# A change to a kernel

A Trainium2 kernel in raw Bass. Each change is traced through the code before it is run; then its result is given, and at the end why.

## The inputs

From the reference program:

~~~python
D_MODEL = 1024
BATCH = 1
SEQ = 256
DEPTH = 2
N_CONV_LAYERS = DEPTH // 2
N_ATTN_LAYERS = DEPTH - N_CONV_LAYERS
N_HEADS = 8
HEAD_DIM = D_MODEL // (2 * N_HEADS)
V_HEAD_DIM = 2 * HEAD_DIM
CONV_WIDTH = 31
FFN_CONV_WIDTH = 3
D_FF = ((8 * D_MODEL // 3 + 255) // 256) * 256
N_BUCKETS = 32
MAX_DISTANCE = 128
MAX_EXACT = N_BUCKETS // 2
Q_BLOCK = 128
EPS = 1e-6
N_MIXERS = 2
CHUNK = 64
RMS_EPS = 1e-6
RWKV_HEAD = 64
RWKV_HEADS = D_MODEL // RWKV_HEAD
DECAY_LORA = max(32, int(round(1.8 * D_MODEL ** 0.5 / 32)) * 32)
A_LORA = max(32, int(round(1.8 * D_MODEL ** 0.5 / 32)) * 32)
GATE_LORA = max(32, int(round(0.6 * D_MODEL ** 0.8 / 32)) * 32)
GN_EPS = 64e-5
N_SHIFT_MIX = 6
SGU_BLOCK = 128
D_SGU = D_MODEL
SGU_GROUPS = 8
SGU_GROUP_DIM = D_SGU // SGU_GROUPS
LN_EPS = 1e-5
D_FF_2 = -(-8 * D_MODEL // (3 * 256)) * 256
N_A = (DEPTH + 1) // N_MIXERS + (0 if N_MIXERS == 2 else 0)
N_B = DEPTH // N_MIXERS
_drawn_inputs = setup_inputs
def setup_inputs(seed=0):
    out = dict(first_inputs(seed))
    for name, value in second_inputs(seed + 1).items():
        if name != "x":
            out[name + "_2"] = value
    return out
def setup_inputs(seed=0):
    import zlib
    import numpy as np
    out = dict(_drawn_inputs(seed))
    spreads = {}
    factors = {'cm_b1': 2.966, 'rwkv_gn_b_2': 3.584, 'sgu_b_in_2': 4.847, 'sgu_ln_b_2': 8.0}
    for name, (base, spread) in spreads.items():
        noise = np.random.default_rng([zlib.crc32(name.encode()), seed]).standard_normal(out[name].shape)
        drawn = base * np.exp(spread * noise) if base else spread * noise
        out[name] = __import__('jax').numpy.asarray(drawn.astype(out[name].dtype))
    for name, factor in factors.items():
        out[name] = (out[name] * factor).astype(out[name].dtype)
    return out
~~~

## The kernel

This version passes the check below. Parts that the changes do not touch are left out, as marked.

~~~python
from contextlib import ExitStack
import math
import numpy as np
import concourse.bass as bass
from concourse import mybir
F32 = mybir.dt.float32
F32R = mybir.dt.float32r
ALU = mybir.AluOpType
ACT = mybir.ActivationFunctionType
AX_X = mybir.AxisListType.X
ds = bass.ds
P = 128
D = 1024
T = 256
DC = D // P
# ... lines 16 to 28 left out
RH = 16
# ... lines 30 to 84 left out
PARAMS = [
# ... lines 86 to 88 left out
    ("norm_g2", 64), ("mix", 48), ("w0", 8), ("a0", 8), ("k_k", 8), ("k_a", 8), ("r_k", 8),
# ... lines 90 to 145 left out
def program(nc, w8, w11, wmod, par, con, xin, relb, crow, lora_in, lora_out, sgu_ws, sgu_bs, out):
    scratch = nc.dram_tensor("rel_bias_rows", (HEADS, 384), F32, kind="Internal").ap()
    with ExitStack() as ctx:
        used = {}
        def S(name):
            if name not in used:
                used[name] = ctx.enter_context(nc.semaphore(name))
            return used[name]
# ... lines 154 to 248 left out
        K_ = at(6, "K_", [P, DC, T])
# ... lines 250 to 256 left out
        KK = at(13, "KK", [P, DC, T])
# ... lines 258 to 263 left out
        kk_tok, gn_root, gn_tok = inv[:, 1, 0:2 * RH], root[:, 0, 0:2 * RH], products[:, 0:2 * RH]
# ... lines 265 to 293 left out
        ps01, ps23, ps45 = (ctx.enter_context(nc.psum_tensor(n, [P, 1024], F32)) for n in ("ps01", "ps23", "ps45"))
        PS = [x[:, 512 * n:512 * (n + 1)] for x in (ps01, ps23, ps45) for n in range(2)]
# ... lines 296 to 299 left out
        def col(name, n=0):
            return par_sb[:, COL[name] + n:COL[name] + n + 1]
# ... lines 302 to 372 left out
        def wait(eng, sem, value):
            if isinstance(value, int) and value <= 0:
                return
            eng.wait_ge(sem, value)
# ... lines 377 to 409 left out
        def _(sp):
            sp.dma_start(cond[0:1], crow).then_inc(S("c_landed"), 16)
            def load_mod(m, s):
                wait(sp, mod_done, slot_free(m, s) if isinstance(m, int) else m)
# ... lines 414 to 418 left out
            def load_unit(name, i, r):
                kt = TILES[name]
                src = w8 if kt == KT else w11
                wait(sp, lo_made, START[name] - 3 + r + 4 * i)
# ... lines 423 to 498 left out
        def _(pe):
# ... lines 500 to 509 left out
            def to_waves(c):
                pe.wait_ge(S("dft_lo"), u_lo(c))
                wait(pe, S("spectrum_made"), c)
# ... lines 513 to 524 left out
            def from_waves(c):
                pe.wait_ge(S("dft_lo"), p_lo(c))
                wait(pe, S("cv_ready"), c)
# ... lines 528 to 544 left out
            def filter_waves():
# ... lines 546 to 554 left out
                for c in range(DC):
                    wait(pe, S("dft_hi"), c if c >= 2 else 0)
# ... lines 557 to 561 left out
            def two_units(name, oh, ol, fresh, after_chunk, beside):
                start = START[name]
                for r in range(2):
                    pe.wait_ge(lo_made, start + r + 1)
                    if not fresh:
                        wait(pe, evac_done, start + r - 3)
# ... lines 568 to 582 left out
            def layer(name, oh, ol, between=None, peel_first=False, fresh=False, after_chunk=None, beside=0, amid=None,
# ... lines 584 to 586 left out
                def body(i, last):
# ... lines 588 to 593 left out
                    for r in range(2 if both else 0, SLOTS):
# ... lines 595 to 598 left out
                        if not (fresh and isinstance(i, int) and i == 0):
                            wait(pe, evac_done, u - 3)
# ... lines 601 to 734 left out
            def scores(n):
# ... lines 736 to 739 left out
                wait(pe, S("att_exp"), 2 * n - 2)
# ... lines 741 to 748 left out
            def turn_probs(m):
                pe.wait_ge(S("att_probs"), m + 1)
                wait(pe, S("aT_copied"), m)
# ... lines 752 to 759 left out
            def weigh_values(m):
                pe.wait_ge(S("v_copied"), 2 * (m // 2) + 2)
                pe.wait_ge(S("aT_copied"), m + 1)
                wait(pe, S("o_copied"), m)
# ... lines 764 to 783 left out
            def attend(s):
                if s % 2 == 0 and s >= 6:
                    wait(pe, S("o_copied"), s - 3)
# ... lines 787 to 798 left out
            for u in range(DC):
# ... lines 800 to 802 left out
                wait(pe, S("v_copied"), 2 * u - 2)
# ... lines 804 to 842 left out
            spread_inverse(("x", 3), 1)
            keep_busy(3, 7)
            layer("ffn1_up", OH, OL, together=True)
            out_layer("ffn1_down", GH, GL, 3, 6)
            norm(4, 7)
            keep_busy(1, 7)
            spread_inverse(("x", 4), 1)
            keep_busy(12, 7)
            def half_sums(src, c, tb):
                return pe.matmul(PS[4][:, RH * tb + 2 * c:RH * tb + 2 * c + 2], src[:, tb * P:(tb + 1) * P], heads_ones[:, 0:P:RN],
                                 start=True, stop=True)
            def spread_halves(dst, by_token, c):
                for tb in range(2):
                    for b in range(2):
                        one = by_token[:, RH * tb + 2 * c + b:RH * tb + 2 * c + b + 1]
                        ins = pe.matmul(dst[RN * b:RN * (b + 1), tb * P:(tb + 1) * P], one.to_broadcast([P, RN]), ident,
                                        start=True, stop=True)
                return ins
            def kk_sum(c):
                pe.wait_ge(S("kksq_ready"), c + 1)
                half_sums((root, inv)[c % 2][:, 0], c, 0)
                half_sums((root, inv)[c % 2][:, 0], c, 1).then_inc(S("kk_summed"), 1)
            def kk_sums(i, r):
                if 4 * i + r >= 2:
                    kk_sum(4 * i + r - 2)
            layer("rw_k", OH, OL, kk_sums, beside=P, together=True)
            pe.wait_ge(S("late_landed"), 96)
            pe.wait_ge(evac_done, START["rw_k"] + 6)
            kk_sum(DC - 2)
            for k in range(DC):
                for j in range(2):
                    pe.wait_ge(S("xs_ready"), DC * j + k + 1)
                    ins = pe.matmul(PS[j][LORA * j:LORA * (j + 1), 0:T], l1[:, k, LORA * j:LORA * (j + 1)], xs[j][:, k],
                                    start=(k == 0), stop=(k == DC - 1))
                    if k == DC - 1:
                        ins.then_inc(S("lora1_done"), 1)
            kk_sum(DC - 1)
            pe.wait_ge(evac_done, START["rw_r"])
            def gate_first(chunks):
                for k in chunks:
                    pe.wait_ge(S("xs_ready"), 2 * DC + k + 1)
                    ins = pe.matmul(PS[2][:, 0:T], l1[:, k, 2 * LORA:2 * LORA + P], xs[2][:, k], start=(k == 0), stop=(k == DC - 1))
                    if k == DC - 1:
                        ins.then_inc(S("lora1_done"), 1)
            def gate_rest():
                for k in range(DC):
                    rows = slice(REST * (k % 4), REST * (k % 4 + 1))
                    ins = pe.matmul(PS[3][rows, 0:T], l1[:, k, 2 * LORA + P:2 * LORA + P + REST], xs[2][:, k],
                                    start=(k < 4), stop=(k >= 4))
                ins.then_inc(S("lora1_done"), 1)
            def second_factors(c):
                for b in range(2):
                    rows = slice(LORA * b, LORA * (b + 1))
                    if 2 <= c < DC - 1:
                        pe.wait_ge(S("lora2_used"), 2 * (c - 2) + b + 1)
                    elif c == DC - 1:
                        pe.wait_ge(S("lora1_used"), 3)
                    else:
                        pe.wait_ge(S("lora1_used"), b + 1)
                    pe.matmul(pair_banks(c)[b][:, 0:T], l2[rows, c * P:(c + 1) * P], root[rows, 0], start=True, stop=True
                              ).then_inc(S("lora2_done"), 1)
            pe.wait_ge(S("lora1_used"), 2)
            second_factors(0)
            second_factors(1)
            gate_first(range(0, 4))
            second_factors(2)
            second_factors(3)
            gate_first(range(4, DC))
            gate_rest()
            second_factors(4)
            second_factors(5)
            second_factors(6)
            second_factors(7)
            pe.wait_ge(S("lora1_used"), 4)
            pe.matmul(PS[3][:, T:2 * T], fold, rest_parts, start=True, stop=True).then_inc(S("lora1_done"), 1)
            pe.wait_ge(S("lora2_used"), 2 * 5 + 2)
            def kk_spreads(i, r):
                k = 4 * i + r
                if k == 0:
                    pe.wait_ge(S("lora2_used"), 2 * DC)
# ... lines 923 to 931 stand in the diff
                    for q in range(4):
                        for j in range(NB):
                            for tb, b in ((0, 2 * half_of + odd), (1, 2 * half_of + 1 - odd)):
                                rows, c, blk = rows_of(b), 4 * half_of + q, slice(BLK * j, BLK * (j + 1))
                                ins = pe.matmul(PS[4 + tb][blk, (4 * b + q) * BLK:(4 * b + q + 1) * BLK],
                                                Bt_[rows, c, tb * P + BLK * j:tb * P + BLK * (j + 1)],
                                                AR[rows, c, tb, 0, blk], start=True, stop=True)
                                if (q, j) == (3, NB - 1):
                                    ins.then_inc(S("dg_made"), 1)
            def decayed_products(tb, g):
                wait(pe, S("at_copied"), 4 * tb + g)
                for q in range(4):
                    for b in (g, g + 1):
                        c = 4 * (b // 2) + q
                        ins = pe.matmul(PS[6 + b % 2][:, q * P:(q + 1) * P], Bt_[rows_of(b), c, tb * P:(tb + 1) * P],
                                        AR[rows_of(b), c, tb, 0], start=True, stop=True)
                        if q == 3:
                            ins.then_inc(S("at_done"), 1)
            def receptance(i, r):
                kk_spreads(i, r)
                if 4 * i + r == 6:
                    pe.wait_ge(S("ara_made"), 2)
                    pe.wait_ge(S("bt_made"), 2)
                    diagonal_products(0)
            layer("rw_r", RH2, RL2, receptance, peel_first=True, peel_all=True)
            pe.wait_ge(S("ara_made"), 4)
            pe.wait_ge(S("bt_made"), 4)
            diagonal_products(1)
            def second_products(i, r):
                if 4 * i + r < 4:
                    decayed_products(*PAIRS[4 * i + r])
            layer("rw_v", OH, OL, second_products, peel_first=True)
            pe.wait_ge(evac_done, START["rw_out"])
            def rw_src(g, q):
                if g < 4:
                    return V_[:, 4 * (g % 2) + q, (g // 2) * P:(g // 2 + 1) * P]
                return (Bt_ if g < 6 else Kt_)[:, 4 * (g % 2) + q, 0:P]
            pe.wait_ge(S("kt_made"), 4)
            for g in range(8):
                wait(pe, S("rwt_copied"), g - 3)
                for q in range(4):
                    if g < 4:
                        ins = pe.matmul(PS[g % 4][:, q * P:(q + 1) * P], rw_src(g, q), centre, start=True, stop=True)
                    else:
                        ins = pe.transpose(PS[g % 4][:, q * P:(q + 1) * P], rw_src(g, q), ident)
                ins.then_inc(S("rwt_done"), 1)
            def gram(tb, g, qs, even_k, odd_k, even_b, odd_b):
                to = (g, even_k, even_b), (g + 1, odd_k, odd_b)
                for q in qs:
                    n = q - qs[0]
                    for b, pk, pb in to:
                        rows, tok, c = rows_of(b), slice(tb * P, (tb + 1) * P), 4 * (b // 2) + q
                        pe.matmul(PS[pk[n // 2]][:, (n % 2) * T:(n % 2 + 1) * T], Kt_[rows, c, tok],
                                  AR[rows, c, tb].rearrange("p a t -> p (a t)"), start=True, stop=True)
                    for b, pk, pb in to:
                        rows, tok, c = rows_of(b), slice(tb * P, (tb + 1) * P), 4 * (b // 2) + q
                        ins = pe.matmul(PS[pb][:, n * P:(n + 1) * P], Bt_[rows, c, tok], AR[rows, c, tb, 1],
                                        start=True, stop=True)
                        if q == qs[-1]:
                            ins.then_inc(S("gram_done"), 1)
            def half_gram(h):
                gram(0, 0, (2 * h, 2 * h + 1), (4,), (6,), 5, 7)
            def pair_gram(k):
                gram(*PAIRS[k], (0, 1, 2, 3), (0, 1), (4, 5), 2, 6)
            def first_x(tb):
                pe.wait_ge(S("tm_made"), 1)
                for n in range(RH * tb, RH * (tb + 1)):
                    for p, (a, m) in enumerate(HALVES):
                        ins = pe.matmul(PS[2 * tb + p][m:m + BLK, (n % RH) * BLK:(n % RH + 1) * BLK], AT[a:m, n, m:m + BLK],
                                        Tm[a:m, n, 0:BLK], start=True, stop=True)
                ins.then_inc(S("level_done"), 1)
            def first_t(tb):
                pe.wait_ge(S("tt_made"), 1)
                pe.wait_ge(S("level_by_act"), tb + 2)
                pe.wait_ge(S("level_by_dve"), tb + 1)
                for n in range(RH * tb, RH * (tb + 1)):
                    to = slice((n % RH) * BLK, (n % RH + 1) * BLK)
                    for p, (a, m) in enumerate(HALVES):
                        pe.matmul(PS[2 * tb + p][a:m, to], X32[m:m + BLK, n], TTd[m:m + BLK, n],
                                  start=True, stop=True)
# ... lines 1012 to 1163 left out
            for c in range(DC):
                wait(pe, S("gn_scaled"), c // 2 - 2)
                spread_halves(PS[5 + c // 2 % 3][:, c % 2 * T:(c % 2 + 1) * T], gn_tok, c).then_inc(S("gn_spread"), 1)
# ... lines 1167 to 1195 left out
            def spatial(g):
                wait(pe, S("sgu_used"), g - 3)
# ... lines 1198 to 1211 left out
        def _(act):
            def weights_hi(name, i, r, kt):
# ... lines 1214 to 1216 left out
                wait(act, mm_done, u - 3)
# ... lines 1218 to 1308 left out
            def conv_ffn_up(name, l):
                def evacuate(i, r, u):
# ... lines 1311 to 1315 left out
                    wait(act, S("prod_made"), pair - 1)
# ... lines 1317 to 1362 left out
            def conv_out(c):
                act.wait_ge(S("dft_summed"), SUMMED["from", c])
                act.activation(cv[:, c], PS[7][:, 0:T], ACT.Identity, bias=col("cm_dwb", c)).then_inc(S("cv_ready"), 1)
            def conv_up(i, r, u):
# ... lines 1367 to 1374 left out
                wait(act, evac_done, START["conv_up"] + 4 * i + r - 3)
# ... lines 1376 to 1396 left out
            for c in range(DC + 1):
                if c < DC:
                    act.wait_ge(S("cv_scaled"), c + 1)
                    act.activation(Y[:, c], cv[:, c], ACT.Silu, bias=col("cm_ln_b", c)).then_inc(S("cv_silu"), 1)
# ... lines 1401 to 1411 left out
            scaled_hi(2, lambda c: col("kv_norm_g", c))
# ... lines 1413 to 1438 left out
            def exponents(n):
# ... lines 1440 to 1442 left out
                wait(act, S("att_probs"), n - 1)
# ... lines 1444 to 1447 left out
            def turned_probs(m):
                nk = P * (m % 2 + 1)
                act.wait_ge(S("aT_done"), m + 1)
                wait(act, S("pv_done"), m - 3)
                act.activation(aT[:, m % 4, 0:nk], PS[6][:, (m % 2) * P:(m % 2) * P + nk], ACT.Copy).then_inc(S("aT_copied"), 1)
            def head_out(m):
# ... lines 1454 to 1457 left out
                if m % 2:
                    act.wait_ge(S("o_copied"), m + 1)
                    wait(act, S("ostat_done"), h - 1)
# ... lines 1461 to 1502 left out
            def keys_out(i, r, u):
                k = 4 * i + r
                act.wait_ge(mm_done, u + 1)
                wait(act, S("kk_summed"), k - 1)
                act.activation((root, inv)[k % 2][:, 0], PS[r][:, 0:T], ACT.Square, scale=col("k_k", k)
                               ).then_inc(S("kksq_ready"), 1)
                act.activation(K_[:, k], PS[r][:, 0:T], ACT.Copy).then_inc(evac_done, 1)
# ... lines 1510 to 1517 left out
            def second_out(c):
                for b, (dst, bias) in enumerate(((W_, "w0"), (A_, "a0"))):
                    act.wait_ge(S("lora2_done"), 2 * c + b + 1)
                    act.activation(dst[:, c], pair_banks(c)[b][:, 0:T], ACT.Sigmoid, bias=col(bias, c)
# ... lines 1522 to 1541 left out
            act.activation(kk_tok, PS[4][:, 0:2 * RH], ACT.Sqrt).then_inc(S("stage_root"), 1)
# ... lines 1543 to 1545 left out
            def decays(i, r, u):
# ... lines 1547 to 1556 left out
                if k in (5, 6):
                    act.wait_ge(S("abt_made"), 2 * (k - 4))
                    for c in range(4 * (k - 5), 4 * (k - 5) + 4):
                        act.activation(A_[:, c], A_[:, c], ACT.Identity, scale=col("k_a", c), bias=mid_ka[:, c:c + 1]
# ... lines 1561 to 1638 left out
            for c in range(4):
                act.activation(G2[:, c], G_[:, c], ACT.Copy, scale=col("gn_w", c)).then_inc(S("g_scaled"), 1)
            z_copy(2)
            for c in range(4, DC):
                act.activation(G2[:, c], G_[:, c], ACT.Copy, scale=col("gn_w", c)).then_inc(S("g_scaled"), 1)
# ... lines 1644 to 1668 left out
            scaled_hi(5, lambda c: col("norm_g2", 2 * DC + c))
# ... lines 1670 to 1673 left out
            scaled_hi(6, lambda c: col("norm_g2", 4 * DC + c))
            def gelu_out(dst, first, k):
                act.wait_ge(S("gelu_input"), first + k + 1)
                act.activation(dst[:, k], tmp[:, k % 4, 0], ACT.Gelu, bias=col("sgu_b_in", (DC if dst is Vs_ else 0) + k)
# ... lines 1678 to 1686 left out
            def gate_norm(i, r, u):
# ... lines 1688 to 1695 left out
                if k in (4, 5):
                    for c in range(4 * (k - 4), 4 * (k - 4) + 4):
                        act.wait_ge(S("v_scaled"), c + 1)
                        act.activation(Vs_[:, c], Vs_[:, c], ACT.Identity, bias=col("sgu_ln_b", c)).then_inc(S("vn_ready"), 1)
# ... lines 1700 to 1711 left out
            scaled_hi(7, lambda c: col("norm_g2", 6 * DC + c))
# ... lines 1713 to 1716 left out
        def _(dve):
            chain = Chain(dve, S("dve_chain"))
            stt = dve.scalar_tensor_tensor
# ... lines 1720 to 1725 left out
            def mod_unit(m, s, landed):
                dve.wait_ge(mod_landed[s], 16 * landed)
                stt(out=mod_at(m, s), in0=mod_at(m, s), scalar=1.0, in1=cond[:], op0=ALU.mult, op1=ALU.mult,
# ... lines 1729 to 1801 left out
            def scaled_lo(c, gain):
                oh_count[0] += 1
                dve.wait_ge(S("oh_ready"), oh_count[0])
                stt(out=OL[:, c], in0=X[:, c], scalar=gain(c), in1=OH[:, c].bitcast(F32), op0=ALU.mult, op1=ALU.subtract
# ... lines 1806 to 1810 left out
            def low_part(src, h, l, c, shift=None):
# ... lines 1812 to 1815 left out
                else:
                    ins = stt(out=l[:, c], in0=src[:, c], scalar=mods[:, shift + c:shift + c + 1],
                              in1=h[:, c].bitcast(F32), op0=ALU.add, op1=ALU.subtract)
                ins.then_inc(operand_ready, 1)
            def norm(n, uses):
                token_inverse(1, S("xroot_ready"), n + 1)
                wait_spread(("x", n))
                for gain, h, l, shift in uses:
                    for c in range(DC + 2):
                        if c < DC:
                            stt(out=HT[:, c], in0=X[:, c], scalar=gain(c), in1=spread(1), op0=ALU.mult, op1=ALU.mult
# ... lines 1827 to 1829 left out
            def par_gain(name, n):
                return lambda c: col(name, n + c)
# ... lines 1832 to 1837 left out
            def scale_gain(n, which):
                l, k = divmod(n, 2)
                chain.link(stt(out=ngain[:, n], in0=mods[:, 48 * l + 8 + 24 * k:48 * l + 16 + 24 * k], scalar=1.0,
# ... lines 1841 to 1865 left out
            def first_norm(c):
                stt(out=HT[:, c], in0=X[:, c], scalar=ngain[:, 0, c:c + 1], in1=inv[:, 1], op0=ALU.mult, op1=ALU.mult
# ... lines 1868 to 1874 left out
            chain.link(dve.tensor_tensor(small[:, 2:3], col("lam", 0), col("lam", 1), ALU.mult))
            chain.link(dve.tensor_tensor(small[:, 3:4], col("lam", 2), col("lam", 3), ALU.mult))
# ... lines 1877 to 1900 left out
            def conv_up(i, r, u):
# ... lines 1902 to 1909 left out
                stt(out=gated[:, c % 2], in0=PS[r - 1][:, 0:T], scalar=col("cm_b1", c), in1=tmp[:, 0, r // 2],
# ... lines 1911 to 1931 left out
            for c in range(DC):
                stt(out=cv[:, c], in0=PS[1][:, 0:T], scalar=-1 / D, in1=cv[:, c], op0=ALU.mult, op1=ALU.add
# ... lines 1934 to 1936 left out
            for c in range(DC):
                stt(out=cv[:, c], in0=cv[:, c], scalar=col("cm_ln_g", c), in1=inv[:, 0], op0=ALU.mult, op1=ALU.mult
# ... lines 1939 to 1955 left out
            def product(q, pair, a, b):
                dve.wait_ge(S("silu_made"), pair + 1)
                wait(dve, S("hidden_split"), pair - 1)
                dve.tensor_tensor(tmp[:, 3, q], a, b, ALU.mult).then_inc(S("prod_made"), 1)
            def conv_ffn_up(name, l):
                units0 = 2 * FC * l
                def evacuate(i, r, u):
# ... lines 1963 to 1967 left out
                    stt(out=t[:, 1:], in0=PS[r][:, 0:T - 1], scalar=par_sb[:, ds(w + 2 * FC, 1)], in1=t[:, 1:],
                        op0=ALU.mult, op1=ALU.add).then_inc(S("tap1_made"), 1)
                    dve.wait_ge(S("tap1_made"), unit + 1)
                    stt(out=t[:, 2:], in0=PS[r][:, 0:T - 2], scalar=par_sb[:, ds(w, 1)], in1=t[:, 2:],
# ... lines 1972 to 2003 left out
            def query_input(c):
                stt(out=HT[:, c], in0=X[:, c], scalar=ngain[:, 2, c:c + 1], in1=inv[:, 1], op0=ALU.mult, op1=ALU.mult
# ... lines 2006 to 2020 left out
            def bias_rest(half):
                four = slice(HEADS // 2 * half, HEADS // 2 * (half + 1))
                dve.wait_ge(S("bias_hi"), 2)
                stt(out=bias_lo[:, four], in0=biasrev[:, four, ::-1], scalar=-1.0, in1=bias[:, four].bitcast(F32),
                    op0=ALU.mult, op1=ALU.subtract).then_inc(S("att_scaled"), 1)
            def beside_queries(i, r, u):
# ... lines 2027 to 2033 left out
                if k == 5:
                    chain.link(dve.tensor_scalar(small[:, 0:1], col("subln_g"), 1.0 - LAMBDA_INIT, None, ALU.mult))
# ... lines 2036 to 2039 left out
            def value_out(c):
                dve.wait_ge(mm_done, START["att_v"] + c + 1)
                wait(dve, S("v_turned"), c - 1)
# ... lines 2043 to 2048 left out
            def lowest(n):
                s, nk = n % 2, P * (n % 2 + 1)
                wait(dve, S("att_exp"), 2 * n - 2)
# ... lines 2052 to 2055 left out
            def probabilities(m):
# ... lines 2057 to 2059 left out
                wait(dve, S("aT_done"), m - 1)
                chain.link(dve.tensor_scalar(aa[:, s, 0:nk], pr[:, s, 1, 0:nk], rs[:, 2 * s + 1:2 * s + 2], neg_lam,
                                             ALU.mult, ALU.mult))
                stt(out=aa[:, s, 0:nk], in0=pr[:, s, 0, 0:nk], scalar=rs[:, 2 * s:2 * s + 1], in1=aa[:, s, 0:nk],
# ... lines 2064 to 2083 left out
            for c in range(DC + 2):
                if c == 4:
                    head_inverse(FIRST_HEADS, HEADS, S("stage_root"), 3)
                if c < DC:
                    dve.wait_ge(S("o_spread"), c + 1)
                    stt(out=O[:, c], in0=O[:, c], scalar=small[:, 0:1], in1=PS[SPREAD_BANK[c]][:, 0:T], op0=ALU.mult, op1=ALU.mult
# ... lines 2090 to 2100 left out
            scale_gain(3, 6 * DC)
            norm(3, [(own_gain(ngain, 3), OH, OL, 48 + 24)])
            conv_ffn_up("ffn1_up", 1)
            next_modulation("ffn1_up")
            gate_gain(3, 7 * DC)
            chain.add(dve.tensor_reduce(fold.rearrange("p (a i) -> p a i", i=REST),
                              ident.rearrange("p (j i) -> p i j", i=REST).unsqueeze(1).to_broadcast([P, 4, REST, 4]), AX_X, ALU.add))
            layer("ffn1_down")
            residual(3)
            early_weight("ffn1_down")
            token_inverse(1, S("xroot_ready"), 5)
            chain.add(dve.memset(H[:, :, 0:1], 0.0))
            def mixed(dst, j, c, sem):
                stt(out=dst, in0=XX[:, c], scalar=col("mix", DC * j + c), in1=H[:, c, 1:], op0=ALU.mult, op1=ALU.add
                    ).then_inc(sem, 1)
            def mixed_xt(j, n, c):
                wait(dve, operand_ready, ready_at["rw_k"] + DC * n + c - 3)
                mixed(xt[:, c % 4], j, c, S("xt_ready"))
            def mixed_lo(n, h, l, c):
                dve.wait_ge(S("xh_ready"), DC * n + c + 1)
                dve.tensor_tensor(l[:, c], xt[:, c % 4], h[:, c].bitcast(F32), ALU.subtract).then_inc(operand_ready, 1)
            wait_spread(("x", 4))
            for p in range(DC // 2 + 1):
                c = 2 * p
                if c < DC:
                    for k in (c, c + 1):
                        stt(out=H[:, k, 1:], in0=X[:, k], scalar=col("norm_g2", k), in1=spread(1), op0=ALU.mult, op1=ALU.mult
                            ).then_inc(S("ht_ready"), 1)
                    if p == 0:
                        chain.sync()
                    dve.wait_ge(S("ht_ready"), 4 * DC + c + 2)
                    dve.tensor_tensor(XX[:, c:c + 2], H[:, c:c + 2, 0:T], H[:, c:c + 2, 1:], ALU.subtract
                                      ).then_inc(S("xx_ready"), 1)
                    dve.wait_ge(S("xx_ready"), p + 1)
                    for k in (c, c + 1):
                        mixed_xt(1, 0, k)
                if p:
                    for k in (c - 2, c - 1):
                        mixed_lo(0, OH, OL, k)
            def low_rank_inputs(i, r, u):
                k = 4 * i + r
                if k < 4:
                    for c in range(4 * (k % 2), 4 * (k % 2) + 4):
                        mixed(xs[k // 2][:, c], 3 + k // 2, c, S("xs_ready"))
                else:
                    p = 2 * (k - 4)
                    for c in (p, p + 1):
                        mixed_xt(0, 1, c)
                    if p:
                        for c in (p - 2, p - 1):
                            mixed_lo(1, RH2, RL2, c)
            layer("rw_k", low_rank_inputs, peel_all=True, made=1)
            for c in range(DC):
                mixed(xs[2][:, c], 5, c, S("xs_ready"))
                if c < 2:
                    mixed_lo(1, RH2, RL2, DC - 2 + c)
            dve.wait_ge(mm_done, START["rw_r"])
            for c in range(DC + 2):
                if c < DC:
                    mixed_xt(2, 2, c)
                if c >= 2:
                    mixed_lo(2, OH, OL, c - 2)
            chain.add(dve.memset(cum[:, :, 0:1], 0.0))
            chain.add(dve.tensor_scalar(mid_ka[:], cols("k_a", 0, DC), -1.0, 1.0, ALU.mult, ALU.add))
            for j in range(2 * DC):
                if j % 2 == 0:
                    dve.wait_ge(S("lora2_used"), j + 1)
                chain.add(dve.tensor_tensor_scan(cum[:, j, 1:P + 1], ones, W_[:, j // 2, (j % 2) * P:(j % 2 + 1) * P], 0.0,
                                                 ALU.mult, ALU.add))
            dve.wait_ge(S("stage_root"), 4)
            chain.link(dve.tensor_scalar(kk_tok, kk_tok, 1e-12, None, ALU.max))
            dve.reciprocal(kk_tok, kk_tok).then_inc(S("kkinv_ready"), 1)
            weights_lo("rw_r", 0, 0, KT)
            chain.sync()
            chain.link(dve.tensor_copy(mid[:, 0], cum[:, :, P // 2]))
            for g in range(4):
                js = slice(4 * g, 4 * g + 4)
                dve.tensor_tensor(cum[:, js], cum[:, js], mid[:, 0, js].unsqueeze(2).to_broadcast([P, 4, P + 1]), ALU.subtract
                                  ).then_inc(S("cum_ready"), 1)
            chain.add(stt(out=centre, in0=heads_ones, scalar=-1 / RN, in1=ident, op0=ALU.mult, op1=ALU.add))
# ... lines 2181 to 2188 stand in the diff
                dve.wait_ge(S("e1_ready"), p + 1)
                stt(out=AR[:, 2 * p:2 * p + 2, :, 0], in0=KK[:, 2 * p:2 * p + 2].rearrange("p c (b t) -> p c b t", b=2),
                    scalar=-1.0, in1=E1[:, 4 * p:4 * p + 4, 0:P].rearrange("p (c b) t -> p c b t", b=2),
                    op0=ALU.mult, op1=ALU.mult).then_inc(S("ara_made"), 1)
            def removal_out(p):
                dve.wait_ge(S("kk_ready"), 2 * p + 2)
                dve.tensor_tensor(Bt_[:, 2 * p:2 * p + 2], KK[:, 2 * p:2 * p + 2], A_[:, 2 * p:2 * p + 2], ALU.mult
                                  ).then_inc(S("abt_made"), 1)
            def removal_decayed(p):
                dve.wait_ge(S("abt_made"), p + 1)
                dve.wait_ge(S("e2_ready"), p + 1)
                dve.tensor_tensor(flat_blocks(Bt_, p), flat_blocks(Bt_, p), E2[:, 4 * p:4 * p + 4, 1:P + 1], ALU.mult
# ... lines 2201 to 2209 stand in the diff
                if k == 3:
                    removal_out(1)
                    removal_in(1)
                    removal_decayed(0)
                if k == 4:
                    removal_out(2)
                    removal_out(3)
                    removal_decayed(1)
                if k == 5:
                    for p in (2, 3):
                        removal_in(p)
                        removal_decayed(p)
                if k >= 6:
                    dve.wait_ge(S("key_scale"), 4 * (k - 5))
                    for p in (2 * k - 12, 2 * k - 11):
                        two = slice(2 * p, 2 * p + 2)
                        dve.tensor_tensor(K_[:, two], K_[:, two], A_[:, two], ALU.mult).then_inc(S("k_scaled"), 1)
            layer("rw_r", key_parts, peel_all=True, made=1)
            def solve_steps(first, end):
                for s in range(first, end):
                    k, m = s + 1, BLK - 1 - s
                    t = products[:, 0:m * k].rearrange("p (t c) -> p t c", c=k)
                    chain.link(dve.tensor_tensor(t, Ld[:, k:, s].unsqueeze(2).to_broadcast([P, m, k]),
                                                 U[:, s, 0:k].unsqueeze(1).to_broadcast([P, m, k]), ALU.mult))
                    chain.link(dve.tensor_tensor(U[:, k:, 0:k], U[:, k:, 0:k], t, ALU.add))
            STEPS = [0, 12, 14, 16, 18, 20, 22, 25, 28]
            def substitution(i, r, u):
                k = 4 * i + r
                if k == 0:
                    dve.wait_ge(S("dg_made"), 8)
                    chain.link(dve.transpose(Ld[:], ps45[:, :].rearrange("p (m t) -> p t m", t=BLK)))
                    dve.sem_inc(S("ld_made"), 1)
                    dve.wait_ge(S("u_started"), 2)
                solve_steps(STEPS[k], STEPS[k + 1])
                p = k % 4
                if k < 4:
                    dve.wait_ge(S("k_scaled"), p + 1)
                    dve.tensor_tensor(flat_blocks(Kt_, p), flat_blocks(K_, p), E2[:, 4 * p:4 * p + 4, 1:P + 1], ALU.mult
                                      ).then_inc(S("kt_made"), 1)
                else:
                    dve.wait_ge(evac_done, START["rw_v"])
                    dve.tensor_tensor(AR[:, 2 * p:2 * p + 2, :, 1], R_[:, 2 * p:2 * p + 2].rearrange("p c (b t) -> p c b t", b=2),
                                      E1[:, 4 * p:4 * p + 4, 1:P + 1].rearrange("p (c b) t -> p c b t", b=2), ALU.mult
                                      ).then_inc(S("arr_made"), 1)
                if k == 7:
                    chain.link(dve.tensor_tensor(dec[:], E1[:, 0::2, P], E2[:, 1::2, 0], ALU.mult))
            layer("rw_v", substitution, peel_all=True, hold=True)
            solve_steps(STEPS[8], BLK - 1)
            def blocks_of(bank, rows, width):
                return bank[rows, :].rearrange("p (n w) -> p n w", w=width)
            both = con_sb[:, CCOL["before"]:CCOL["before"] + 2 * P].unsqueeze(1).to_broadcast([P, 2, 2 * P])
            def over_heads(m):
                return m.unsqueeze(1).to_broadcast([P, 4, P])
            def gram_masks(k, b):
                dve.wait_ge(S("gram_done"), 2 * k + b % 2 + 3)
                wait(dve, S("yc_done"), k - 1)
                first = 4 * (b % 2)
                for g in range(2):
                    chain.add(dve.tensor_tensor(apk[k % 2][:, b % 2, 2 * g:2 * g + 2],
                                                PS[first + g][:, :].rearrange("p (q t) -> p q t", q=2), both, ALU.mult))
                dve.tensor_tensor(apb[k % 2][:, b % 2], PS[first + 2][:, :].rearrange("p (q t) -> p q t", q=4),
                                  over_heads(const("upto")), ALU.mult).then_inc(S("apb_made"), 1)
            def half_masks(h):
                for b in range(2):
                    dve.wait_ge(S("gram_done"), 2 * h + b + 1)
                    two = slice(2 * h, 2 * h + 2)
                    chain.add(dve.tensor_tensor(apk[0][:, b, two], PS[4 + 2 * b][:, :].rearrange("p (q t) -> p q t", q=2),
                                                both, ALU.mult))
                    dve.tensor_tensor(apb[0][:, b, two], PS[5 + 2 * b][:, 0:T].rearrange("p (q t) -> p q t", q=2),
                                      const("upto").unsqueeze(1).to_broadcast([P, 2, P]), ALU.mult).then_inc(S("apb_made"), 1)
            def state_out(k):
                tb, g = PAIRS[k]
                dve.wait_ge(S("state_done"), k + 1)
                dve.wait_ge(S("zeros_made"), 5)
                for b in (g, g + 1):
                    rows, first = rows_of(b), head(b, 0)
                    dve.tensor_tensor(SZ[rows, first:first + 7:2], PS[3 if k % 2 else 7][rows, 0:4 * RN].rearrange("p (q i) -> p q i", q=4),
                                      dec[rows, 4 * (b // 2):4 * (b // 2) + 4].unsqueeze(2).to_broadcast([RN, 4, RN]),
                                      ALU.mult).then_inc(S("state_made"), 1)
            dve.wait_ge(S("kt_made"), 4)
# ... lines 2290 to 2325 left out
            for c in range(DC):
                stt(out=BON[:, c], in0=R_[:, c], scalar=col("r_k", c), in1=K_[:, c], op0=ALU.mult, op1=ALU.mult
# ... lines 2328 to 2337 left out
            for c in range(DC):
                dve.wait_ge(S("bon_by_v"), c // 2 + 1)
                chain.add(stt(out=BON[:, c], in0=BON[:, c], scalar=col("gn_b", c), in1=G_[:, c], op0=ALU.add, op1=ALU.mult))
# ... lines 2341 to 2391 left out
            def gate_norm(i, r, u):
                k = 4 * i + r
                gelu_input(k, START["sgu_u"])
                if k == 1:
                    dve.wait_ge(S("channel_sum"), 2)
                    for c in range(DC):
                        stt(out=Vs_[:, c], in0=PS[7][:, 0:T], scalar=-1 / D, in1=Vs_[:, c], op0=ALU.mult, op1=ALU.add
# ... lines 2399 to 2403 left out
                if k in (4, 5):
                    for c in range(4 * (k - 4), 4 * (k - 4) + 4):
                        stt(out=Vs_[:, c], in0=Vs_[:, c], scalar=col("sgu_ln_w", c), in1=spread(0), op0=ALU.mult, op1=ALU.mult
# ... lines 2407 to 2427 left out
        def _(pool):
            def add_up(n):
                for c in range(1, DC - 1):
                    pool.wait_ge(S("ysq_ready"), DC * n + c + 1)
                    wait(pool, S("sq_added"), (DC - 2) * (n - 1) + c - 1)
# ... lines 2433 to 2453 left out
            pool.wait_ge(S("kk_ready"), DC)
# ... lines 2455 to 2483 left out
def kernel(**inputs):
# ... lines 2485 to 2505 left out
    given = {
# ... lines 2507 to 2512 left out
        "k_k": _columns(a["rwkv_k_k_2"]), "k_a": _columns(a["rwkv_k_a_2"]), "r_k": _columns(a["rwkv_r_k_2"]),
# ... lines 2514 to 2542 left out
~~~

## The check

Each version is built for the chip and then run in the instruction-level simulator with its race detector on. The run must end, and the outputs must be finite and agree with the reference within bounds. A version can fail by a data race, a semaphore race, a deadlock, NaN or inf, wrong values, a read of memory that it has not written, or a refusal by the build. The simulator fills memory that was never written with NaN and refuses most reads of bytes that still belong to an earlier tile. The race detector takes semaphore waits and drains, with what follows from them, as order. Queue order serves between TensorE's matmuls and transposes, except in the row-tile case below; on another engine it does not order a compute instruction's write after an earlier compute instruction's read, whatever the distance. It also counts as data races, when nothing orders them, two engines on one PSUM bank and 32-partition quadrant, reads included; two matmuls from different row tiles of one tiling mode into one bank and quadrant; and two Pool instructions in which different Q7 cores both read or both write the same 16 partitions, the cores being counted from each operand's start partition. A wait on an engine's compute instruction covers its earlier compute instructions. Most reads of SBUF or PSUM bytes last written under another tensor's name are refused, padding included.

## Change 1, to the kernel above

~~~diff
--- before.py
+++ after.py
@@ -923,9 +923,9 @@
                     pe.wait_ge(S("lora1_used"), 5)
                 if k == 1:
                     pe.wait_ge(S("kkinv_ready"), 1)
-                for c in range(max(3 * k - 3, 0), min(3 * k, DC)):
-                    wait(pe, S("kk_ready"), c - 2)
-                    spread_halves(PS[5 + c % 3][:, 0:T], kk_tok, c).then_inc(S("kk_spread"), 1)
+                for c in {1: range(0, 6), 2: range(6, DC)}.get(k, ()):
+                    wait(pe, S("kk_ready"), c - 2 if c >= 6 else 0)
+                    spread_halves(PS[5 + c % 3][:, T * (c // 3 % 2):T * (c // 3 % 2 + 1)], kk_tok, c).then_inc(S("kk_spread"), 1)
             def diagonal_products(half_of):
                 for odd in range(2):
                     wait(pe, S("dg_made"), 4 * half_of + 2 * odd)
@@ -2181,8 +2181,9 @@
             def flat_blocks(x, p):
                 return x[:, 2 * p:2 * p + 2].rearrange("p c (b t) -> p (c b) t", b=2)
             def key_direction(c):
-                dve.wait_ge(S("kk_spread"), c + 1)
-                stt(out=KK[:, c], in0=K_[:, c], scalar=col("k_k", c), in1=PS[5 + c % 3][:, 0:T], op0=ALU.mult, op1=ALU.mult
+                dve.wait_ge(S("kk_spread"), c + 4 if c < 3 else c + 1)
+                stt(out=KK[:, c], in0=K_[:, c], scalar=col("k_k", c),
+                    in1=PS[5 + c % 3][:, T * (c // 3 % 2):T * (c // 3 % 2 + 1)], op0=ALU.mult, op1=ALU.mult
                     ).then_inc(S("kk_ready"), 1)
             def removal_in(p):
                 dve.wait_ge(S("kk_ready"), 2 * p + 2)
@@ -2201,9 +2202,8 @@
                                   ).then_inc(S("bt_made"), 1)
             def key_parts(i, r, u):
                 k = 4 * i + r
-                if k < 3:
-                    for c in range(3 * k, min(3 * k + 3, DC)):
-                        key_direction(c)
+                for c in {0: range(0, 6), 1: range(6, DC)}.get(k, ()):
+                    key_direction(c)
                 if k == 2:
                     removal_out(0)
                     removal_in(0)
~~~

### Trace

**1. The diff, hunk by hunk.**
- Hunk 1, PE `kk_spreads`: the eight spreads move from k = 1, 2, 3 (3 + 3 + 2) to k = 1, 2 (6 + 2). The destination becomes column half `c // 3 % 2` of `PS[5 + c % 3]`. The `kk_ready` wait stays only for c >= 6.
- Hunk 2, DVE `key_direction`: the wait on `kk_spread` becomes c + 4 for c < 3, and the PSUM source uses the same half.
- Hunk 3, DVE `key_parts`: c = 0..5 at k = 0 and c = 6, 7 at k = 1. Affected are KK, K_, banks 5 to 7, `kk_spread` and `kk_ready`.

**2. Addresses.** With T = 256, the destinations are:
- c = 0, 1, 2: banks 5, 6, 7, columns 0:256.
- c = 3, 4, 5: banks 5, 6, 7, columns 256:512.
- c = 6, 7: banks 5, 6, columns 0:256 (6 // 3 % 2 = 0, 7 // 3 % 2 = 0).

A bank holds 512 fp32, so the upper half ends exactly at its edge. The reader's expression is identical to the writer's. `spread_halves` covers rows 0:64 and 64:128 and columns 0:128 and 128:256 of its `dst`, so all 128 x 256 elements read have been written.

**3. Does the second `start=True` in a bank spoil the first half?** The spread of c = 3 clears bits over bank 5 while c = 0's result waits there unread. The Trainium skill's PSUM page says that `first_mm` clears written bits over the zero region but keeps the data. No later matmul accumulates onto those columns: every matmul in `spread_halves` carries `start=True, stop=True`. Within one call the tb = 1 matmul already clears the bits of the tb = 0 columns in the same bank and quadrants, so the pattern is not new. The values survive.

**4. Does PE write a bank while DVE reads its other half?** The collision rule is by bank and quadrant, so disjoint columns give no protection. DVE runs `dve.wait_ge(S("kk_spread"), c + 4 if c < 3 else c + 1)`:
- c = 0 waits for 4, so spreads 0 to 3 are complete. Bank 5 has both halves written before the read.
- c = 1 waits for 5 (spread 4 done, bank 6). PE may still be writing c = 5, which is bank 7.
- c = 2 waits for 6 (spread 5 done, bank 7).
- c = 3, 4, 5 wait for 4, 5, 6, already reached.

Each increment sits on the last matmul of its spread, and matmuls complete in program order, so a count covers the earlier ones. The larger count for the first three is what separates the halves.

**5. Reuse of banks 5 and 6 by c = 6, 7.** PE runs `wait(pe, S("kk_ready"), c - 2 if c >= 6 else 0)`.
- c = 6 waits for 4: key directions 0 to 3 are done, which includes both readers of bank 5 (0 and 3).
- c = 7 waits for 5: the readers of bank 6 (1 and 4) are done.

DVE may meanwhile read c = 5 in bank 7, which PE does not touch. DVE then waits for 7 and 8. `kk_ready` comes from one queue in order, on the reading instruction itself, so 4 cannot be met by any other mix.

**6. Is the dropped wait for c = 3, 4, 5 needed?** It used to protect the lower half from an unread c = 0, 1, 2. Those results now stay in the lower half, and step 4 keeps their reads later. The value 0 makes `wait` return at once. Older users of these banks: `pe.wait_ge(S("lora2_used"), 2 * DC)` at k = 0 stands ahead on PE for the low-rank outputs. c = 0, 1, 2 access the same three banks first, immediately before, and gain no new neighbour. The lines defining `pair_banks` are left out, but a bank-level conflict from there would meet c = 0, 1, 2 equally under their unchanged waits.

**7. Deadlock.** DVE at k = 0 needs count 6, which PE gives at its k = 1. PE at k = 1 waits for `kkinv_ready`, signalled by the reciprocal before DVE's layer begins, and for no `kk_ready`. DVE at k = 1 needs 7 and 8, from PE's k = 2, which needs `kk_ready` 4 and 5 from DVE's k = 0. The old pairing was also DVE step k on PE step k + 1 (c = 0..2 at 0 and 1, c = 3..5 at 1 and 2), with PE's k = 2 waiting for DVE's k = 0. No dependency reaches further ahead than before. Had c = 3 kept its old wait of 1, PE and DVE would wait on each other; the new expression avoids that. The layer body of DVE is left out, but it needs nothing farther ahead.

**8. Coverage of the callbacks.** `.get(k, ())` returns an empty tuple for other k. {0..5} and {6, 7} give each c once on both engines, in ascending order, so the counts end at 8. `receptance` still calls `kk_spreads` for every unit, with i a plain integer under `peel_all=True`.

**9. Later users of the banks.** `diagonal_products(0)` at k = 6 writes banks 4 and 5 after `ara_made` 2, signalled by `removal_in(1)` at DVE k = 3. That is behind key direction 6 on the same engine, and the wait covers earlier instructions. Banks 6 and 7 are next written by `decayed_products` during rw_v, after still later waits. `removal_in(p)` waits for 2p + 2, and all eight are now made before k = 2.

**10. KK written earlier.** KK[:, 3:6] moves to k = 0 and KK[:, 6:8] to k = 1. Any tensor sharing that slot must be dead by then. The slot map is left out. The spread order puts the writes behind all PE work up to unit 1's start, including the `xs` reads. KK[:, 0:3] already was written at k = 0, so only a buffer released chunk by chunk during rw_r would show a difference; none appears in print.

**11. Pool.** `pool.wait_ge(S("kk_ready"), DC)` is now met about one unit earlier. What follows is left out. The count still implies that all spreads of `kk_tok` and all K_ reads by key directions are done, but it no longer implies unit 3's matmuls. Whether that is relied on cannot be read here.

**12. Operand legality.** `stt` keeps one PSUM input, K_ in SBUF and a `[P, 1]` scalar. The fp32 source begins at a 4-byte multiple. Shapes stay [128, 256].

**13. Weighing.** No fault follows from the printed lines. The riskiest new access is DVE's read of bank 5's lower half for c = 0 beside PE's write of its upper half for c = 3, and the count `c + 4` closes it. What remains is the earlier release of Pool and the earlier KK writes against unseen lines. The forecast is a pass.

Verdict before the run: it passes the check (chance of passing: 86 in 100).

### Result

The version passed the check.

## Why change 1 passed

A near version failed with a data race:

~~~text
PsumBankConflict: PSUM bank conflict (core 0): DVE READ(ps45) and the earlier PE WRITE(ps45) both use PSUM bank 5, partitions 0-31, and nothing orders them: the earlier instruction is PE instruction #5450 and engine DVE is only synchronized with PE instructions through #5439.
Prior Instruction I-5166 :  PE Matmult out=[dt.float32@ps45_set+896:[[1024, 64], [1, 128]]] in=[dt.float32@con_sb_55_set:[[1456, 128], [1, 128]], dt.float32@inv_57_set+278:[[512, 128], [0, 64]]] start_tensor_calc=True stop_tensor_calc=True tile_size=(128, 64) tile_position=(0, 0) 
[cut]
~~~

From that version to this one:

~~~diff
--- before.py
+++ after.py
@@ -925,5 +925,5 @@
                     pe.wait_ge(S("kkinv_ready"), 1)
                 for c in {1: range(0, 6), 2: range(6, DC)}.get(k, ()):
-                    wait(pe, S("kk_ready"), c - 5)
+                    wait(pe, S("kk_ready"), c - 2 if c >= 6 else 0)
                     spread_halves(PS[5 + c % 3][:, T * (c // 3 % 2):T * (c // 3 % 2 + 1)], kk_tok, c).then_inc(S("kk_spread"), 1)
             def diagonal_products(half_of):
@@ -2182,5 +2182,5 @@
                 return x[:, 2 * p:2 * p + 2].rearrange("p c (b t) -> p (c b) t", b=2)
             def key_direction(c):
-                dve.wait_ge(S("kk_spread"), c + 1)
+                dve.wait_ge(S("kk_spread"), c + 4 if c < 3 else c + 1)
                 stt(out=KK[:, c], in0=K_[:, c], scalar=col("k_k", c),
                     in1=PS[5 + c % 3][:, T * (c // 3 % 2):T * (c // 3 % 2 + 1)], op0=ALU.mult, op1=ALU.mult
~~~

Six spreads now share banks 5, 6 and 7. The likeliest place to break was DVE's read of c = 0 in bank 5, columns 0:256, beside PE's write of c = 3 in columns 256:512. The deciding rule, from the PSUM page and the message, is that order is needed per bank and 32-partition quadrant, so disjoint columns do not help.

`dve.wait_ge(S("kk_spread"), c + 4 if c < 3 else c + 1)` holds each lower-half read until the upper half of that bank has been written.

The near version waited for `c + 1`, and its `c - 5` gave c = 3 no wait at all. Its message fits this. `ps45_set+896` is bank 5, column 384, so tb = 1 of an upper half. `inv_57_set+278` is 256 + 22, and 22 = 16 + 2·3 + 0, so the PE write is c = 3, b = 0. The DVE read's operand is cut off; c = 0 is likely, since DVE was synchronized only through #5439, before #5450.

The other changed wait keeps reuse safe: c = 6 needs `kk_ready` 4 and c = 7 needs 5, so both readers of the bank are finished. With `c - 5` these counts were 1 and 2, which leave readers 3 and 4 uncovered; that pair was not run separately.

The trace in hindsight. Step 4 decided it, by counting 4, 5 and 6 for the first three reads; step 5 closed the reuse by c = 6 and 7, and step 7 excluded a cycle. Step 6 (`pair_banks`), step 7 (the layer body), step 10 (the slot map) and step 11 (what follows the Pool wait) rested on left-out lines. The pass settles for the check that neither the earlier KK writes nor the earlier release of Pool makes a reported fault; it does not settle them for the chip.

To carry over. When two results are packed into column halves of one PSUM bank, check that each read of one half waits for the write of the other, or that write for the read, and that reuse of the bank waits for both readers, because the conflict is by bank and quadrant.
